# A change to a kernel

A Trainium2 kernel in Tile for eight cores. Each change is traced through the code before it is run; then its result is given, and at the end why.

## The inputs

From the reference program:

~~~python
D_MODEL = 1024
BATCH = 1
SEQ = 256
DEPTH = 1
CHUNK = 64
EPS = 1e-6
MLA_HEADS = D_MODEL // 128
MLA_NOPE = 64
MLA_ROPE = 32
MLA_V = 64
Q_LORA = D_MODEL // 4
KV_LORA = D_MODEL // 8
ROPE_THETA = 10000.0
Q_BLOCK = 128
CA_HEADS = D_MODEL // 128
CA_DIM = 64
CA_LEFT = 8
CA_BAND = (CA_LEFT + 1) * CHUNK
REL_MAX = 256
REL_SIZE = CHUNK + REL_MAX
MIX_WIDTH = MLA_HEADS * MLA_V + CA_HEADS * CA_DIM
IN_WIDTH = Q_LORA + KV_LORA + MLA_ROPE + 3 * CA_HEADS * CA_DIM
N_EXPERTS = 32
TOP_K = 4
D_EXPERT = D_MODEL
SWIGLU_LIMIT = 7.0
SWIGLU_ALPHA = 1.702
ROW_BLOCK = 256
kernel_name = 'hybrid_mla_chunkattn_moe'
_drawn_inputs = setup_float32
def setup_float32(seed: int = 0) -> dict:
    key = jax.random.key(0)
    ks = jax.random.split(key, 24)
    L, D, E, F = DEPTH, D_MODEL, N_EXPERTS, D_EXPERT
    nrm = lambda k, shape, s: jax.random.normal(k, shape, jnp.float32) * s
    gain = lambda k, shape: 1.0 + 0.02 * jax.random.normal(k, shape, jnp.float32)
    return {
        'x': nrm(ks[0], (BATCH, SEQ, D), 1.0),
        'c': nrm(ks[1], (BATCH, D), 1.0),
        'w_ada': nrm(ks[2], (L, D, 6 * D), D ** -0.5),
        'b_ada': nrm(ks[3], (L, 6 * D), 0.02),
        'g_pre_mix': gain(ks[4], (L, D)),
        'g_post_mix': gain(ks[5], (L, D)),
        'g_pre_ffn': gain(ks[6], (L, D)),
        'g_post_ffn': gain(ks[7], (L, D)),
        'w_in': nrm(ks[8], (L, D, IN_WIDTH), D ** -0.5),
        'g_q': gain(ks[9], (L, Q_LORA)),
        'w_qb': nrm(ks[10], (L, Q_LORA, MLA_HEADS * (MLA_NOPE + MLA_ROPE)), Q_LORA ** -0.5),
        'g_kv': gain(ks[11], (L, KV_LORA)),
        'w_kvb': nrm(ks[12], (L, KV_LORA, MLA_HEADS * (MLA_NOPE + MLA_V)), KV_LORA ** -0.5),
        'rel_bias': nrm(ks[13], (L, CA_HEADS, REL_SIZE), 0.5),
        'w_o': nrm(ks[14], (L, MIX_WIDTH, D), MIX_WIDTH ** -0.5),
        'w_router': nrm(ks[15], (L, D, E), D ** -0.5),
        'b_router': nrm(ks[16], (L, E), 0.01),
        'w_gu': nrm(ks[17], (L, E, D, 2 * F), D ** -0.5),
        'b_gu': nrm(ks[18], (L, E, 2 * F), 0.02),
        'w_down': nrm(ks[19], (L, E, F, D), F ** -0.5),
        'b_down': nrm(ks[20], (L, E, D), 0.02),
    }
def setup_float32(seed=0):
    import zlib
    import numpy as np
    out = dict(_drawn_inputs(seed))
    spreads = {}
    factors = {'g_post_ffn': 6.283, 'g_q': 3.543, 'b_gu': 6.095, 'b_down': 8.0}
    for name, (base, spread) in spreads.items():
        noise = np.random.default_rng([zlib.crc32(name.encode()), seed]).standard_normal(out[name].shape)
        drawn = base * np.exp(spread * noise) if base else spread * noise
        out[name] = __import__('jax').numpy.asarray(drawn.astype(out[name].dtype))
    for name, factor in factors.items():
        out[name] = (out[name] * factor).astype(out[name].dtype)
    return out
def setup_inputs():
    return {k: jnp.asarray(v).astype(jnp.bfloat16) for k, v in setup_float32(0).items()}
~~~

## The kernel

This version passes the check below. Parts that the changes do not touch are left out, as marked.

~~~python
import numpy as np
from concourse import bass, mybir
F32 = mybir.dt.float32
F16 = mybir.dt.float16
BF = mybir.dt.bfloat16
ALU = mybir.AluOpType
ACTF = mybir.ActivationFunctionType
AX = mybir.AxisListType
ET = mybir.EngineType
EPS = 1e-6
NS = 64
DEPTH = 3
WA, WB = 8, 3
def input_shard_spec():
    C = ("core_a", "core_b", "hbm")
    return {
        "w_ada": (None, None, C),
        "b_ada": (None, C),
        "rel_bias": (None, C, None),
        "w_qb": (None, None, C),
        "w_kvb": (None, None, C),
        "w_o": (None, None, C),
        "w_gu": (None, C, None, None),
        "b_gu": (None, C, None),
        "w_down": (None, C, None, None),
        "b_down": (None, C, None),
    }
def _tables():
    half = 16
    inv = 10000.0 ** (-np.arange(half, dtype=np.float64) / half)
    ang = np.arange(256, dtype=np.float64)[None, :] * inv[:, None]
    cos = np.concatenate([np.cos(ang)] * 2, 0)
    sin = np.concatenate([np.sin(ang)] * 2, 0)
    return np.concatenate([cos, sin], 0).astype(np.float32)
def kernel(tc, ins, outs):
    nc = tc.nc
    out = outs[0]
    G = [list(range(8))]
    V, S, T, P, SY = nc.vector, nc.scalar, nc.tensor, nc.gpsimd, nc.sync
    pid = nc.partition_id()
    from contextlib import ExitStack
    es = ExitStack()
    with es:
        cst = es.enter_context(tc.sbuf_pool(name="cst", bufs=1))
        wk = es.enter_context(tc.sbuf_pool(name="wk", bufs=1))
        wp = es.enter_context(tc.sbuf_pool(name="wp", bufs=1))
        esH = ExitStack()
        pH = esH.enter_context(tc.sbuf_pool(name="pH", bufs=1))
        esA = ExitStack()
        pA = esA.enter_context(tc.sbuf_pool(name="pA", bufs=1))
        def ct(shape, dt, name):
            return cst.tile(shape, dt, name=name)
        cur = [wk]
        OUT = {"ssx", "hT", "oT", "x", "xT", "gT", "modT", "rko", "go", "goT", "x1all", "g2", "e1", "aoall", "A2f", "r2", "r12", "bgT"}
        INA = {"cT", "wada", "bada", "gall", "xnT"}
        def wt(shape, dt, name):
            p = pH if name in ("hT", "xT") else wk if name in OUT else pA if name in INA else cur[0]
            return p.tile(shape, dt, name=name)
        identf = ct([128, 128], F32, "identf")
        P.memset(identf[:], 0.0)
        P.affine_select(out=identf[:], in_=identf[:], compare_op=ALU.not_equal, fill=1.0, base=0,
                        pattern=[[-1, 128]], channel_multiplier=1)
        identb = ct([128, 128], BF, "identb")
        V.tensor_copy(identb[:], identf[:])
        identh = ct([128, 128], F16, "identh")
# ... lines 66 to 75 left out
        P.affine_select(out=tri[:], in_=onesh[:], compare_op=ALU.is_gt, fill=0.0, base=0,
                        pattern=[[1, 128]], channel_multiplier=-1)
# ... lines 78 to 80 left out
        P.affine_select(out=selm[:], in_=onesf[0:48, :].rearrange("p (c t) -> p c t", t=16),
                        compare_op=ALU.is_equal, fill=0.0, base=-40, pattern=[[-1, 8], [0, 16]],
                        channel_multiplier=1)
        blk = ct([128, 8, 16], F32, "blk")
        t16 = ct([128, 8, 16], F32, "t16")
        P.affine_select(out=t16[:], in_=onesf[:].rearrange("p (c t) -> p c t", t=16), compare_op=ALU.is_equal,
                        fill=0.0, base=0, pattern=[[-16, 8], [-1, 16]], channel_multiplier=1)
        V.tensor_reduce(out=blk[:, 0, :], in_=t16[:].rearrange("p c t -> p t c"), axis=AX.X, op=ALU.add)
# ... lines 89 to 91 left out
        P.affine_select(out=skr[:], in_=onesh[0:64, 0:64], compare_op=ALU.is_equal, fill=0.0, base=0,
                        pattern=[[0, 2], [-1, 32]], channel_multiplier=1)
        skr2 = ct([64, 64], F16, "skr2")
        P.affine_select(out=skr2[:], in_=onesh[0:64, 0:64], compare_op=ALU.is_equal, fill=0.0, base=-32,
                        pattern=[[0, 2], [-1, 32]], channel_multiplier=1)
# ... lines 97 to 106 left out
        def rows(ap, n):
            return ap.rearrange("(k p) -> k p", p=128)
        stream = []
        def chain(i, depth):
            if len(stream) >= depth:
                tc.add_manual_dep(
                    i.ins,
                    stream[-depth].ins.name,
                    mybir.DependencyInfo(mybir.DependencyClass.Sync, mybir.DependencyReason.DATA),
                    reason="load depth",
                )
            stream.append(i)
        def ld(out, in_):
            chain(SY.dma_start(out=out, in_=in_), 5)
        cT = wt([128, 8], BF, "cT")
# ... lines 122 to 124 left out
        wada = wt([128, 8, 768], BF, "wada")
# ... lines 126 to 128 left out
        bada = wt([6, 128], BF, "bada")
# ... lines 130 to 148 left out
        BT = wt([128, 256], BF, "BT")
# ... lines 150 to 162 left out
        wr = wt([128, 8, 32], BF, "wr")
        ld(out=wr[:], in_=ins["w_router"][0].rearrange("(k p) n -> p k n", p=128))
        gall = wt([27, 128], BF, "gall")
        for r0, n, nm in ((0, 8, "g_pre_mix"), (8, 8, "g_pre_ffn"), (16, 8, "g_post_mix"), (24, 2, "g_q"), (26, 1, "g_kv")):
            P.dma_start(out=gall[r0 : r0 + n, :], in_=rows(ins[nm][0, :], n))
        brb = wt([128, 32], BF, "brb")
        brs = ins["b_router"][0, :]
        P.dma_start(out=brb[:], in_=bass.AP(brs.tensor, brs.offset, [[0, 128], [1, 32]]))
        gpf = ins["g_post_ffn"][0, :]
        gpo = wt([128, 128], BF, "gpo")
        P.dma_start(out=gpo[:], in_=bass.AP(gpf.tensor, gpf.offset, [[128, 8], [0, 16], [1, 128]]))
        bgr = wt([128, 128], BF, "bgr")
        V.memset(bgr[64:128, :], 0.0)
        P.dma_start(out=bgr[0:64, :], in_=ins["b_gu"][0].rearrange("e (m f) -> (e m) f", f=128))
        bdn = wt([4, 1024], BF, "bdn")
        P.dma_start(out=bdn[:], in_=ins["b_down"][0])
        wgu_t, wdn_t, parts = {}, {}, []
# ... lines 180 to 186 left out
        def weights(n, after=None):
            for _ in range(n):
                if not parts:
                    return
                kind, e, j, g, src = parts.pop(0)
                if kind == "gu":
                    if g == 0:
                        wgu_t[e, j] = wp.tile([128, 8, 2, 256], BF, tag="gu", bufs=11, name=f"gu{e}{j}")
                    i = SY.dma_start(out=wgu_t[e, j][:, :, g, :], in_=src)
                else:
                    wdn_t[e, j] = wp.tile([128, 2, 1024], BF, tag="dn", bufs=11, name=f"dn{e}{j}")
                    i = SY.dma_start(out=wdn_t[e, j][:], in_=src)
                if after is not None:
                    tc.add_manual_dep(
                        i.ins,
                        after.ins.name,
                        mybir.DependencyInfo(mybir.DependencyClass.Sync, mybir.DependencyReason.DATA),
                        reason="exchange first",
                    )
                chain(i, DEPTH)
# ... lines 207 to 215 left out
        cur[0] = pA
        xnT = wt([128, 8, 256], F32, "xnT")
        xT = wt([128, 8, 256], BF, "xT")
        modT = wt([128, 48], F32, "modT")
        e1 = wt([48, 128], F32, "e1")
        hT = wt([128, 8, 256], F16, "hT")
        gT = wt([128, 27], F32, "gT")
        A1 = wt([128, 8], F32, "A1")
        with tc.psum_pool(name="ps0", bufs=1) as ps:
# ... lines 225 to 234 left out
            pm = ps.tile([128, 6, 2], F32, name="pm")
# ... lines 236 to 241 left out
            pmr = ps.tile([6, 128], F32, name="pmr")
# ... lines 243 to 256 left out
            for t in range(2):
                pxt = ps.tile([128, 8, 128], BF, name="pxt", tag="pxt", bufs=2)
# ... lines 259 to 263 left out
                prb = ps.tile([128, 128], F32, name="prb", tag="prb", bufs=2)
# ... lines 265 to 269 left out
            pgl = ps.tile([128, 28], BF, name="pgl", tag="pgl")
            T.transpose(pgl[:, 0:27], gall[:], identb[0:27, 0:27])
            V.tensor_copy(gT[:], pgl[:, 0:27])
            pmt = ps.tile([128, 48], F32, name="pmt", tag="pmr")
# ... lines 274 to 282 left out
        esA.close()
        esB = ExitStack()
        cur[0] = esB.enter_context(tc.sbuf_pool(name="pB", bufs=1, reuse_waits="tile"))
        oT = wt([128, 256], F16, "oT")
        with tc.psum_pool(name="ps1", bufs=1, reuse_waits="tile") as ps:
            zkv = ps.tile([128, 2, 128], F32, name="zkv")
            zc = ps.tile([128, 2, 256], F32, name="zc")
# ... lines 290 to 309 left out
            zk = ps.tile([64, 256], F32, name="zk")
            for k in range(8):
                T.matmul(zk[:], lhsT=wkr[:, k, :], rhs=hT[:, k, :], start=(k == 0), stop=(k == 7))
            pq = ps.tile([128, 256], F32, name="pq", tag="pa", bufs=2)
# ... lines 314 to 319 left out
            pst = ps.tile([128, 2], F32, name="pst", tag="pst")
# ... lines 321 to 328 left out
            zqk = ps.tile([128, 256], F32, name="zqk")
# ... lines 330 to 333 left out
            pkt = ps.tile([128, 256], F16, name="pkt", tag="pa", bufs=2)
# ... lines 335 to 338 left out
            pk = ps.tile([128, 256], F32, name="pk", tag="pa", bufs=2)
# ... lines 340 to 346 left out
            zv = ps.tile([128, 2, 64], F32, name="zv")
# ... lines 348 to 351 left out
            pv = ps.tile([128, 2, 64], F32, name="pv", tag="pst")
# ... lines 353 to 358 left out
        with tc.psum_pool(name="ps2", bufs=1, reuse_waits="tile") as ps:
            pT = wt([128, 2, 2, 256], F16, "pT")
            po = ps.tile([128, 256], F32, name="po", tag="po")
            nm = wt([128, 2, 2], F32, "nm")
            sm = wt([128, 2, 2], F32, "sm")
            for t in range(2):
                w = 128 * (t + 1)
                ts_ = slice(t * 128, t * 128 + 128)
                for hd in (1, 0):
                    sp = ps.tile([128, 256], F32, name="sp", tag="sp", bufs=2)
# ... lines 369 to 386 left out
                    pp = ps.tile([128, 2, 128], F16, name="pp", tag="pp", bufs=2)
# ... lines 388 to 402 left out
            A2f = wt([128, 8], F32, "A2f")
            V.scalar_tensor_tensor(A2f[:], modT[:, 32:40], 1.0, gT[:, 8:16], ALU.add, ALU.mult)
            af = wt([128, 8], F32, "af")
            V.tensor_tensor(af[:], modT[:, 16:24], gT[:, 16:24], ALU.mult)
            aA = wt([128, 8], F32, "aA")
            V.tensor_tensor(aA[:], A2f[:], af[:], ALU.mult)
            dga = wt([128, 128], F32, "dga")
            V.tensor_scalar(dga[:], identf[:], af[:, bass.ds(pid, 1)], None, ALU.mult)
            pab = ps.tile([128, 128], F32, name="pab", tag="vec", bufs=2)
# ... lines 412 to 414 left out
            wru = wt([128, 32], F32, "wru")
            V.tensor_scalar(wru[:], wr[:, bass.ds(pid, 1), :].rearrange("p o e -> p (o e)"),
                            aA[:, bass.ds(pid, 1)], None, ALU.mult)
            wr2 = wt([128, 8, 32], F32, "wr2")
            V.tensor_tensor(wr2[:], wr[:], A2f[:].unsqueeze(2).to_broadcast([128, 8, 32]), ALU.mult)
            wrh = wt([128, 8, 64], F16, "wrh")
            V.tensor_copy(wrh[:, :, 0:32], wr2[:])
            V.tensor_tensor(wrh[:, :, 32:64], wr2[:], wrh[:, :, 0:32], ALU.subtract)
            pw = ps.tile([128, 2, 64], F32, name="pw", tag="vec", bufs=2)
# ... lines 424 to 427 left out
            W = wt([128, 2, 32], F32, "W")
            V.tensor_copy(W[:], pw[:, :, 0:32])
            V.tensor_tensor(W[:], pw[:, :, 32:64], W[:], ALU.add)
            wrf = wt([128, 8, 32], F32, "wrf")
            V.tensor_copy(wrf[:], wr[:])
            pc = ps.tile([128, 32], F32, name="pc", tag="vec", bufs=2)
            for k in range(8):
                T.matmul(pc[:], lhsT=modT[:, 24 + k : 25 + k].to_broadcast([128, 128]), rhs=wrf[:, k, :],
                         start=(k == 0), stop=(k == 7))
            Cb = wt([128, 32], F32, "Cb")
            V.tensor_tensor(Cb[:], pc[:], brb[:], ALU.add)
            pg2 = ps.tile([128, 128], F32, name="pg2", tag="vec", bufs=2)
# ... lines 440 to 446 left out
            po2 = ps.tile([128, 2, 128], F32, name="po2")
# ... lines 448 to 453 left out
            pot = ps.tile([128, 256], F32, name="pot", tag="po")
# ... lines 455 to 465 left out
            pu = ps.tile([128, 2, 32], F32, name="pu", tag="vec", bufs=2)
# ... lines 467 to 481 left out
            weights(len(parts), after=red)
            U = wt([128, 2, 32], F32, "U")
# ... lines 484 to 488 left out
            m2 = wt([128, 2], F32, "m2")
# ... lines 490 to 496 left out
            r12 = wt([128, 2], F32, "r12")
            V.tensor_tensor(r12[:], r1[:], r2[:], ALU.mult)
# ... lines 499 to 517 left out
            prk = ps.tile([128, 3, 32], F32, name="prk", tag="sp", bufs=2)
# ... lines 519 to 527 left out
            flg = ct([1, 16], mybir.dt.int32, "flg")
            cnt = ct([1, 6], F32, "cnt")
            V.tensor_copy(cnt[:, 0:4], prk[0:1, 2, bass.ds(pid * 4, 4)])
            V.tensor_tensor(cnt[:, 4:5], cnt[:, 0:1], cnt[:, 1:2], ALU.max)
            V.tensor_tensor(cnt[:, 5:6], cnt[:, 2:3], cnt[:, 3:4], ALU.max)
            V.tensor_scalar(flg[:, 0:6], cnt[:], 64.0, None, ALU.is_gt)
            V.tensor_scalar(flg[:, 8:12], cnt[:, 0:4], 128.0, None, ALU.is_gt)
# ... lines 535 to 543 left out
            pgt = ps.tile([4, 256], F16, name="pgt", tag="pp", bufs=2)
# ... lines 545 to 557 left out
        esH.close()
        wk2 = es.enter_context(tc.sbuf_pool(name="pD", bufs=1, reuse_waits="tile"))
        cur[0] = wk2
        CE = (ET.PE, ET.Activation, ET.DVE)
        with tc.psum_pool(name="ps3", bufs=1, reuse_waits="tile") as ps:
            def onehots(e0, ne, s0):
                n = ne * NS
                rb_ = rko[:, :, e0 : e0 + ne].unsqueeze(3).to_broadcast([128, 2, ne, NS])
                ib = iota[:, s0 : s0 + NS].unsqueeze(1).to_broadcast([128, ne, NS])
                eq = wk2.tile([128, 2, n], F16, name="eq", tag=f"eq{ne}", bufs=1)
                ohx = wk2.tile([128, 2, n], F16, name="ohx", tag=f"ohx{ne}", bufs=1)
                oha = wk2.tile([128, 2, n], F16, name="oha", tag=f"oha{ne}", bufs=1)
                pg = wk2.tile([128, 2, ne, 2, NS], F16, name="pg", tag=f"pg{ne}", bufs=1)
                for t in range(2):
                    V.tensor_tensor(eq[:, t, :].rearrange("p (e s) -> p e s", e=ne), ib, rb_[:, t], ALU.is_equal)
                    S.activation(out=ohx[:, t, :], in_=eq[:, t, :], func=ACTF.Copy, scale=r2[:, t : t + 1])
                    V.tensor_scalar(oha[:, t, :], eq[:, t, :], r12[:, t : t + 1], None, ALU.mult)
                for t in range(2):
                    for e in range(ne):
                        V.tensor_scalar(
                            pg[:, t, e, :, :],
                            eq[:, t, e * NS : (e + 1) * NS].unsqueeze(1).to_broadcast([128, 2, NS]),
                            go[:, t, e0 + e : e0 + e + 1], None, ALU.mult)
                return ohx, oha, pg
            def gather(ohx, oha, ne):
                n = ne * NS
                xe = wk2.tile([128, 8, n], F16, name="xe", tag=f"xe{ne}", bufs=1)
                for kk in range(8):
                    ks = slice(kk * 128, (kk + 1) * 128)
                    px = ps.tile([128, n], F32, name="px", tag="h", bufs=2)
                    for t in range(2):
                        T.matmul(px[:], lhsT=x[:, t, ks], rhs=ohx[:, t, :], start=(t == 0), stop=False)
                    for t in range(2):
                        T.matmul(px[:], lhsT=aoall[:, t, ks], rhs=oha[:, t, :], start=False, stop=(t == 1))
                    if kk % 2 == 0:
                        S.activation(out=xe[:, kk, :], in_=px[:], func=ACTF.Identity,
                                     scale=A2f[:, kk : kk + 1], bias=modT[:, 24 + kk : 25 + kk])
                    else:
                        V.tensor_scalar(xe[:, kk, :], px[:], A2f[:, kk : kk + 1], modT[:, 24 + kk : 25 + kk],
                                        ALU.mult, ALU.add)
                return xe
            def gates_T(pg, e, nm_, tag, bufs):
                pgp = ps.tile([128, 256], F16, name="pgp", tag="y", bufs=2)
                for t in range(2):
                    T.transpose(pgp[:, t * 128 : (t + 1) * 128], pg[:, t, e, :, :].rearrange("p a s -> p (a s)"),
                                identh[:])
                pgT = wk2.tile([128, 256], F16, name=nm_, tag=tag, bufs=bufs)
                S.copy(pgT[:], pgp[:])
                return pgT
            ohx, oha, pg = onehots(0, 4, 0)
            xe = gather(ohx, oha, 4)
            pgTs = [gates_T(pg, e, f"pgT{e}", f"pgT{e}", 1) for e in range(4)]
            acc = [ps.tile([128, 1024], F32, name=f"acc{t}") for t in range(2)]
# ... lines 611 to 614 left out
            def expert(e, xe, c0, pgT, last):
                py = ps.tile([128, 512], F32, name="py", tag="y", bufs=2)
                for j in range(4):
                    hp = ps.tile([128, 4, NS], F32, name="hp", tag="h", bufs=2)
                    gu = wgu_t[e, j]
                    for g in range(2):
                        for i in range(2):
                            m = e * 16 + g * 8 + j * 2 + i
                            T.matmul(hp[:, g * 2 + i, :], lhsT=bgr[:],
                                     rhs=identb[:, m : m + 1].to_broadcast([128, NS]), start=True, stop=False)
                            for k in range(8):
                                T.matmul(hp[:, g * 2 + i, :], lhsT=gu[:, k, g, i * 128 : (i + 1) * 128],
                                         rhs=xe[:, k, c0 : c0 + NS], start=False, stop=(k == 7))
                    gt = wk2.tile([128, 2, NS], F32, name="gt", tag="gt", bufs=2)
                    V.tensor_scalar(gt[:], hp[:, 0:2, :], 7.0, None, ALU.min)
                    th = wk2.tile([128, 2, NS], F32, name="thx", tag="thx", bufs=2)
                    S.activation(out=th[:], in_=gt[:], func=ACTF.Tanh, scale=0.851)
                    up = wk2.tile([128, 2, NS], F32, name="up", tag="up", bufs=2)
                    V.tensor_scalar(up[:], hp[:, 2:4, :], 7.0, -7.0, ALU.min, ALU.max)
                    V.scalar_tensor_tensor(gt[:], th[:], 1.0, gt[:], ALU.add, ALU.mult)
                    ac = wk2.tile([128, 2, NS], F16, name="ac", tag="ac", bufs=3)
                    V.scalar_tensor_tensor(ac[:], up[:], 1.0, gt[:], ALU.add, ALU.mult)
                    for i in range(2):
                        for n in range(2):
                            T.matmul(py[n * NS : (n + 1) * NS, :], lhsT=ac[:, i, :],
                                     rhs=wdn_t[e, j][:, i, n * 512 : (n + 1) * 512],
                                     start=(j == 0 and i == 0), stop=(j == 3 and i == 1))
                y = wk2.tile([128, 512], F16, name="y", tag="ysb", bufs=2)
                S.activation(out=y[:, 0:256], in_=py[:, 0:256], func=ACTF.Copy, scale=0.5)
                V.tensor_scalar(y[:, 256:512], py[:, 256:512], 0.5, None, ALU.mult)
                for t in range(2):
                    for n in range(2):
                        T.matmul(acc[t][:, n * 512 : (n + 1) * 512], lhsT=pgT[n * NS : (n + 1) * NS, t * 128 : (t + 1) * 128],
                                 rhs=y[n * NS : (n + 1) * NS, :], start=False, stop=last)
            def overflow(e, s0):
                ohx, oha, pg = onehots(e, 1, s0)
                xo = gather(ohx, oha, 1)
                expert(e, xo, 0, gates_T(pg, 0, "pgTo", "pgTo", 1), False)
            def overflow_pair(p):
                anyf = nc.values_load(flg[0:1, 4 + p : 5 + p], engines=CE, min_val=0, max_val=1)
                with tc.If(anyf > 0, preferred_fallthrough_block=True, label=f"pair{p}"):
                    for e in (2 * p, 2 * p + 1):
                        f1 = nc.values_load(flg[0:1, e : e + 1], engines=CE, min_val=0, max_val=1)
                        with tc.If(f1 > 0):
                            overflow(e, 64)
                            f2 = nc.values_load(flg[0:1, 8 + e : 9 + e], engines=CE, min_val=0, max_val=1)
                            with tc.If(f2 > 0):
                                overflow(e, 128)
                                overflow(e, 192)
            for p in range(2):
                tc.mark_branch_hint_location(f"pair{p}", "LikelyTaken", engines=CE)
                if p == 0:
                    expert(0, xe, 0, pgTs[0], False)
                    expert(1, xe, NS, pgTs[1], False)
                else:
                    expert(2, xe, 2 * NS, pgTs[2], False)
                overflow_pair(p)
            expert(3, xe, 3 * NS, pgTs[3], True)
            fs = wt([128, 2, 1024], BF, "fs")
            S.copy(fs[:, 0, :], acc[0][:])
            V.tensor_copy(fs[:, 1, :], acc[1][:])
            fr = wt([128, 8, 2, 128], BF, "fr")
# ... lines 677 to 683 left out
            pf = ps.tile([128, 256], F32, name="pf", tag="y", bufs=2)
# ... lines 685 to 694 left out
            pfs = ps.tile([128, 2], F32, name="pfs", tag="h", bufs=2)
# ... lines 696 to 702 left out
            fa = wt([128, 2, 1024], BF, "fa")
# ... lines 704 to 714 left out
~~~

## The check

Each version is built for the chip and then run in the instruction-level simulator with its race detector on. The run must end, and the outputs must be finite and agree with the reference within bounds. A version can fail by a data race, a semaphore race, a deadlock, NaN or inf, wrong values, a read of memory that it has not written, or a refusal by the build. The simulator fills memory that was never written with NaN and refuses most reads of bytes that still belong to an earlier tile. Tile gives a tile its slot at its first write; tiles of one tag take their slots in the order in which the code first writes them, while other ready work may be reordered; a deadlock over slots is found when the kernel is built. The race detector takes semaphore waits and drains, with what follows from them, as order. Queue order serves between TensorE's matmuls and transposes, except in the row-tile case below; on another engine it does not order a compute instruction's write after an earlier compute instruction's read, whatever the distance. It also counts as data races, when nothing orders them, two engines on one PSUM bank and 32-partition quadrant, reads included; two matmuls from different row tiles of one tiling mode into one bank and quadrant; and two Pool instructions in which different Q7 cores both read or both write the same 16 partitions, the cores being counted from each operand's start partition. A wait on an engine's compute instruction covers its earlier compute instructions. Most reads of SBUF or PSUM bytes last written under another tensor's name are refused, padding included.

## Change 1, to the kernel above

~~~diff
--- before.py
+++ after.py
@@ -8,7 +8,7 @@
 AX = mybir.AxisListType
 ET = mybir.EngineType
 EPS = 1e-6
-NS = 64
+NS = 128
 DEPTH = 3
 WA, WB = 8, 3
 def input_shard_spec():
@@ -44,17 +44,18 @@
         cst = es.enter_context(tc.sbuf_pool(name="cst", bufs=1))
         wk = es.enter_context(tc.sbuf_pool(name="wk", bufs=1))
         wp = es.enter_context(tc.sbuf_pool(name="wp", bufs=1))
-        esH = ExitStack()
-        pH = esH.enter_context(tc.sbuf_pool(name="pH", bufs=1))
+        esL = ExitStack()
+        pL = esL.enter_context(tc.sbuf_pool(name="pL", bufs=1))
         esA = ExitStack()
         pA = esA.enter_context(tc.sbuf_pool(name="pA", bufs=1))
         def ct(shape, dt, name):
             return cst.tile(shape, dt, name=name)
-        cur = [wk]
-        OUT = {"ssx", "hT", "oT", "x", "xT", "gT", "modT", "rko", "go", "goT", "x1all", "g2", "e1", "aoall", "A2f", "r2", "r12", "bgT"}
-        INA = {"cT", "wada", "bada", "gall", "xnT"}
+        cur = [pL]
+        OUT = {"modT", "rko", "go", "goT", "x1all", "g2", "A2f", "r2", "hx", "bgT", "bdn"}
+        INL = {"hT", "xT", "gT", "e1", "oT", "ssx", "bada"}
+        INA = {"cT", "wada", "gall", "xnT"}
         def wt(shape, dt, name):
-            p = pH if name in ("hT", "xT") else wk if name in OUT else pA if name in INA else cur[0]
+            p = wk if name in OUT else pL if name in INL else pA if name in INA else cur[0]
             return p.tile(shape, dt, name=name)
         identf = ct([128, 128], F32, "identf")
         P.memset(identf[:], 0.0)
@@ -165,17 +166,6 @@
         gall = wt([27, 128], BF, "gall")
         for r0, n, nm in ((0, 8, "g_pre_mix"), (8, 8, "g_pre_ffn"), (16, 8, "g_post_mix"), (24, 2, "g_q"), (26, 1, "g_kv")):
             P.dma_start(out=gall[r0 : r0 + n, :], in_=rows(ins[nm][0, :], n))
-        brb = wt([128, 32], BF, "brb")
-        brs = ins["b_router"][0, :]
-        P.dma_start(out=brb[:], in_=bass.AP(brs.tensor, brs.offset, [[0, 128], [1, 32]]))
-        gpf = ins["g_post_ffn"][0, :]
-        gpo = wt([128, 128], BF, "gpo")
-        P.dma_start(out=gpo[:], in_=bass.AP(gpf.tensor, gpf.offset, [[128, 8], [0, 16], [1, 128]]))
-        bgr = wt([128, 128], BF, "bgr")
-        V.memset(bgr[64:128, :], 0.0)
-        P.dma_start(out=bgr[0:64, :], in_=ins["b_gu"][0].rearrange("e (m f) -> (e m) f", f=128))
-        bdn = wt([4, 1024], BF, "bdn")
-        P.dma_start(out=bdn[:], in_=ins["b_down"][0])
         wgu_t, wdn_t, parts = {}, {}, []
         for e in range(4):
             gu_src = ins["w_gu"][0, e].rearrange("(k p) (g f) -> p k g f", p=128, g=2)
@@ -184,6 +174,10 @@
                 for g in range(2):
                     parts.append(("gu", e, j, g, gu_src[:, :, g, j * 256 : (j + 1) * 256]))
                 parts.append(("dn", e, j, 0, dn_src[:, 2 * j : 2 * j + 2, :]))
+        def wtile(shape, kind, e, j):
+            if 11 <= e * 4 + j < 13:
+                return cur[0].tile(shape, BF, name=f"{kind}{e}{j}")
+            return wp.tile(shape, BF, tag=kind, bufs=11, name=f"{kind}{e}{j}")
         def weights(n, after=None):
             for _ in range(n):
                 if not parts:
@@ -191,10 +185,10 @@
                 kind, e, j, g, src = parts.pop(0)
                 if kind == "gu":
                     if g == 0:
-                        wgu_t[e, j] = wp.tile([128, 8, 2, 256], BF, tag="gu", bufs=11, name=f"gu{e}{j}")
+                        wgu_t[e, j] = wtile([128, 8, 2, 256], "gu", e, j)
                     i = SY.dma_start(out=wgu_t[e, j][:, :, g, :], in_=src)
                 else:
-                    wdn_t[e, j] = wp.tile([128, 2, 1024], BF, tag="dn", bufs=11, name=f"dn{e}{j}")
+                    wdn_t[e, j] = wtile([128, 2, 1024], "dn", e, j)
                     i = SY.dma_start(out=wdn_t[e, j][:], in_=src)
                 if after is not None:
                     tc.add_manual_dep(
@@ -221,6 +215,7 @@
         hT = wt([128, 8, 256], F16, "hT")
         gT = wt([128, 27], F32, "gT")
         A1 = wt([128, 8], F32, "A1")
+        bgT = wt([128, 64], F32, "bgT")
         with tc.psum_pool(name="ps0", bufs=1) as ps:
             cf = wt([128, 8], F32, "cf")
             V.tensor_copy(cf[:], cT[:])
@@ -254,6 +249,16 @@
                 S.activation(out=junk[:], in_=x[:, t, :], func=ACTF.Square, accum_out=ssx[:, t : t + 1])
             P.tensor_scalar(msx[:], ssx[:], 1.0 / 1024, EPS, ALU.mult, ALU.add)
             P.tensor_tensor(rx[:], msx[:], mhalf[:, 0:2], ALU.pow)
+            brb = wt([128, 32], BF, "brb")
+            brs = ins["b_router"][0, :]
+            P.dma_start(out=brb[:], in_=bass.AP(brs.tensor, brs.offset, [[0, 128], [1, 32]]))
+            gpf = ins["g_post_ffn"][0, :]
+            gpo = wt([128, 128], BF, "gpo")
+            P.dma_start(out=gpo[:], in_=bass.AP(gpf.tensor, gpf.offset, [[128, 8], [0, 16], [1, 128]]))
+            bgr = wt([64, 128], BF, "bgr")
+            P.dma_start(out=bgr[:], in_=ins["b_gu"][0].rearrange("e (m f) -> (e m) f", f=128))
+            bdn = wt([4, 1024], BF, "bdn")
+            P.dma_start(out=bdn[:], in_=ins["b_down"][0])
             for t in range(2):
                 pxt = ps.tile([128, 8, 128], BF, name="pxt", tag="pxt", bufs=2)
                 for k in range(8):
@@ -280,6 +285,30 @@
                 else:
                     S.activation(out=hT[:, k, :], in_=xnT[:, k, :], func=ACTF.Identity,
                                  scale=A1[:, k : k + 1], bias=modT[:, k : k + 1])
+            A2f = wt([128, 8], F32, "A2f")
+            V.scalar_tensor_tensor(A2f[:], modT[:, 32:40], 1.0, gT[:, 8:16], ALU.add, ALU.mult)
+            af = pL.tile([128, 8], F32, name="af")
+            V.tensor_tensor(af[:], modT[:, 16:24], gT[:, 16:24], ALU.mult)
+            aA = pL.tile([128, 8], F32, name="aA")
+            V.tensor_tensor(aA[:], A2f[:], af[:], ALU.mult)
+            dga = pL.tile([128, 128], F32, name="dga")
+            V.tensor_scalar(dga[:], identf[:], af[:, bass.ds(pid, 1)], None, ALU.mult)
+            wru = pL.tile([128, 32], F32, name="wru")
+            V.tensor_scalar(wru[:], wr[:, bass.ds(pid, 1), :].rearrange("p o e -> p (o e)"),
+                            aA[:, bass.ds(pid, 1)], None, ALU.mult)
+            wr2 = pL.tile([128, 8, 32], F32, name="wr2")
+            V.tensor_tensor(wr2[:], wr[:], A2f[:].unsqueeze(2).to_broadcast([128, 8, 32]), ALU.mult)
+            wrh = pL.tile([128, 8, 64], F16, name="wrh")
+            V.tensor_copy(wrh[:, :, 0:32], wr2[:])
+            V.tensor_tensor(wrh[:, :, 32:64], wr2[:], wrh[:, :, 0:32], ALU.subtract)
+            shh = pL.tile([128, 2, 8], F16, name="shh")
+            V.tensor_copy(shh[:, 0, :], modT[:, 24:32])
+            V.tensor_tensor(shh[:, 1, :], modT[:, 24:32], shh[:, 0, :], ALU.subtract)
+            pbg = ps.tile([128, 64], BF, name="pbg", tag="pgl")
+            T.transpose(pbg[:], bgr[:], identb[0:64, 0:64])
+            V.tensor_copy(bgT[:], pbg[:])
+            bgv = bgT[:].rearrange("p (e g m) -> p e g m", e=4, g=2)
+            V.tensor_scalar(bgv[:, :, 1, :], bgv[:, :, 1, :], 1.0, None, ALU.add)
         esA.close()
         esB = ExitStack()
         cur[0] = esB.enter_context(tc.sbuf_pool(name="pB", bufs=1, reuse_waits="tile"))
@@ -400,26 +429,10 @@
             with tc.collective(replica_groups=G, shared_outs=[oall[:]], sems=1) as cc:
                 inc = cc.remote_dma_broadcast_einops(oall[:], oT[:], remote_sem=cc.sems[0], repeat="R p f -> S p R f")
                 cc.wait_inc(cc.sems[0], inc, acquire=[oall[:]])
-            A2f = wt([128, 8], F32, "A2f")
-            V.scalar_tensor_tensor(A2f[:], modT[:, 32:40], 1.0, gT[:, 8:16], ALU.add, ALU.mult)
-            af = wt([128, 8], F32, "af")
-            V.tensor_tensor(af[:], modT[:, 16:24], gT[:, 16:24], ALU.mult)
-            aA = wt([128, 8], F32, "aA")
-            V.tensor_tensor(aA[:], A2f[:], af[:], ALU.mult)
-            dga = wt([128, 128], F32, "dga")
-            V.tensor_scalar(dga[:], identf[:], af[:, bass.ds(pid, 1)], None, ALU.mult)
             pab = ps.tile([128, 128], F32, name="pab", tag="vec", bufs=2)
             T.matmul(pab[:], lhsT=onesf[:], rhs=dga[:], start=True, stop=True)
             abc = wt([128, 128], F32, "abc")
             V.tensor_copy(abc[:], pab[:])
-            wru = wt([128, 32], F32, "wru")
-            V.tensor_scalar(wru[:], wr[:, bass.ds(pid, 1), :].rearrange("p o e -> p (o e)"),
-                            aA[:, bass.ds(pid, 1)], None, ALU.mult)
-            wr2 = wt([128, 8, 32], F32, "wr2")
-            V.tensor_tensor(wr2[:], wr[:], A2f[:].unsqueeze(2).to_broadcast([128, 8, 32]), ALU.mult)
-            wrh = wt([128, 8, 64], F16, "wrh")
-            V.tensor_copy(wrh[:, :, 0:32], wr2[:])
-            V.tensor_tensor(wrh[:, :, 32:64], wr2[:], wrh[:, :, 0:32], ALU.subtract)
             pw = ps.tile([128, 2, 64], F32, name="pw", tag="vec", bufs=2)
             for t in range(2):
                 for k in range(8):
@@ -428,12 +441,11 @@
             W = wt([128, 2, 32], F32, "W")
             V.tensor_copy(W[:], pw[:, :, 0:32])
             V.tensor_tensor(W[:], pw[:, :, 32:64], W[:], ALU.add)
-            wrf = wt([128, 8, 32], F32, "wrf")
-            V.tensor_copy(wrf[:], wr[:])
             pc = ps.tile([128, 32], F32, name="pc", tag="vec", bufs=2)
             for k in range(8):
-                T.matmul(pc[:], lhsT=modT[:, 24 + k : 25 + k].to_broadcast([128, 128]), rhs=wrf[:, k, :],
-                         start=(k == 0), stop=(k == 7))
+                for hl in range(2):
+                    T.matmul(pc[:], lhsT=shh[:, hl, k : k + 1].to_broadcast([128, 128]), rhs=wr[:, k, :],
+                             start=(k == 0 and hl == 0), stop=(k == 7 and hl == 1))
             Cb = wt([128, 32], F32, "Cb")
             V.tensor_tensor(Cb[:], pc[:], brb[:], ALU.add)
             pg2 = ps.tile([128, 128], F32, name="pg2", tag="vec", bufs=2)
@@ -479,13 +491,15 @@
             sv = stall[:].rearrange("p r (t s) -> p t s r", t=2)
             sg = wt([128, 2, 3], F32, "sg")
             red = V.tensor_reduce(out=sg[:], in_=sv[:, :, 32:35, :], axis=AX.X, op=ALU.add)
-            weights(len(parts), after=red)
+            weights(33 - WA - WB, after=red)
             U = wt([128, 2, 32], F32, "U")
             for t in range(2):
                 V.tensor_reduce(out=U[:, t, :], in_=sv[:, t, 0:32, :], axis=AX.X, op=ALU.add)
             r1 = wt([128, 2], F32, "r1")
             P.tensor_scalar(r1[:], sg[:, :, 0], 1.0 / 1024, EPS, ALU.mult, ALU.add)
             P.tensor_tensor(r1[:], r1[:], mhalf[:, 0:2], ALU.pow)
+            hx = wt([128, 2, 1024], F16, "hx")
+            V.scalar_tensor_tensor(hx[:, 0, :], aoall[:, 0, :], r1[:, 0:1], x[:, 0, :], ALU.mult, ALU.add)
             m2 = wt([128, 2], F32, "m2")
             P.tensor_tensor(m2[:], sg[:, :, 2], r1[:], ALU.mult)
             P.tensor_tensor(m2[:], m2[:], sg[:, :, 1], ALU.add)
@@ -494,8 +508,10 @@
             r2 = wt([128, 2], F32, "r2")
             P.tensor_scalar(r2[:], m2[:], 1.0 / 1024, EPS, ALU.mult, ALU.add)
             P.tensor_tensor(r2[:], r2[:], mhalf[:, 0:2], ALU.pow)
-            r12 = wt([128, 2], F32, "r12")
-            V.tensor_tensor(r12[:], r1[:], r2[:], ALU.mult)
+            V.scalar_tensor_tensor(hx[:, 1, 0:512], aoall[:, 1, 0:512], r1[:, 1:2], x[:, 1, 0:512], ALU.mult, ALU.add)
+            hq = wt([128, 512], F16, "hq")
+            P.tensor_scalar(hq[:], aoall[:, 1, 512:1024], r1[:, 1:2], None, ALU.mult)
+            P.tensor_tensor(hx[:, 1, 512:1024], hq[:], x[:, 1, 512:1024], ALU.add)
             Lg = wt([128, 2, 32], F32, "Lg")
             for t in range(2):
                 V.scalar_tensor_tensor(W[:, t, :], U[:, t, :], r1[:, t : t + 1], W[:, t, :], ALU.mult, ALU.add)
@@ -525,13 +541,16 @@
             V.scalar_tensor_tensor(rk[:], prk[:, 0:2, :], 1.0, msk[:], ALU.add, ALU.mult)
             rko = wt([128, 2, 4], F32, "rko")
             V.tensor_scalar(rko[:], rk[:, :, bass.ds(pid * 4, 4)], -1.0, None, ALU.add)
-            flg = ct([1, 16], mybir.dt.int32, "flg")
-            cnt = ct([1, 6], F32, "cnt")
-            V.tensor_copy(cnt[:, 0:4], prk[0:1, 2, bass.ds(pid * 4, 4)])
-            V.tensor_tensor(cnt[:, 4:5], cnt[:, 0:1], cnt[:, 1:2], ALU.max)
-            V.tensor_tensor(cnt[:, 5:6], cnt[:, 2:3], cnt[:, 3:4], ALU.max)
-            V.tensor_scalar(flg[:, 0:6], cnt[:], 64.0, None, ALU.is_gt)
-            V.tensor_scalar(flg[:, 8:12], cnt[:, 0:4], 128.0, None, ALU.is_gt)
+            flg = ct([1, 2], mybir.dt.int32, "flg")
+            cnt = ct([1, 4], F32, "cnt")
+            fg = ct([1, 6], F32, "fg")
+            V.tensor_copy(cnt[:], prk[0:1, 2, bass.ds(pid * 4, 4)])
+            cv = cnt[:].rearrange("o (p e) -> o e p", e=2)
+            V.tensor_tensor(fg[:, 0:2], cv[:, 0, :], cv[:, 1, :], ALU.max)
+            V.tensor_scalar(fg[:, 0:2], fg[:, 0:2], 128.0, 4.0, ALU.is_gt, ALU.mult)
+            V.tensor_scalar(fg[:, 2:4], cv[:, 1, :], 64.0, 2.0, ALU.is_gt, ALU.mult)
+            V.scalar_tensor_tensor(fg[:, 2:4], cv[:, 0, :], 64.0, fg[:, 2:4], ALU.is_gt, ALU.add)
+            V.tensor_tensor(flg[:], fg[:, 0:2], fg[:, 2:4], ALU.max)
             for t in range(2):
                 V.scalar_tensor_tensor(ex[:, t, :], ex[:, t, :], 1.0, msk[:, t, :], ALU.mult, ALU.mult,
                                        accum_out=gs[:, t : t + 1])
@@ -555,9 +574,10 @@
                                                     rearrange="R (S t) h d -> S (R t) h d")
                 cc.wait_inc(cc.sems[0], i2, acquire=[x1all[:]])
         esC.close()
-        esH.close()
+        esL.close()
         wk2 = es.enter_context(tc.sbuf_pool(name="pD", bufs=1, reuse_waits="tile"))
         cur[0] = wk2
+        weights(len(parts))
         CE = (ET.PE, ET.Activation, ET.DVE)
         with tc.psum_pool(name="ps3", bufs=1, reuse_waits="tile") as ps:
             def onehots(e0, ne, s0):
@@ -566,29 +586,23 @@
                 ib = iota[:, s0 : s0 + NS].unsqueeze(1).to_broadcast([128, ne, NS])
                 eq = wk2.tile([128, 2, n], F16, name="eq", tag=f"eq{ne}", bufs=1)
                 ohx = wk2.tile([128, 2, n], F16, name="ohx", tag=f"ohx{ne}", bufs=1)
-                oha = wk2.tile([128, 2, n], F16, name="oha", tag=f"oha{ne}", bufs=1)
-                pg = wk2.tile([128, 2, ne, 2, NS], F16, name="pg", tag=f"pg{ne}", bufs=1)
+                pg = wk2.tile([128, 2, n], F16, name="pg", tag=f"pg{ne}", bufs=1)
                 for t in range(2):
                     V.tensor_tensor(eq[:, t, :].rearrange("p (e s) -> p e s", e=ne), ib, rb_[:, t], ALU.is_equal)
                     S.activation(out=ohx[:, t, :], in_=eq[:, t, :], func=ACTF.Copy, scale=r2[:, t : t + 1])
-                    V.tensor_scalar(oha[:, t, :], eq[:, t, :], r12[:, t : t + 1], None, ALU.mult)
                 for t in range(2):
                     for e in range(ne):
-                        V.tensor_scalar(
-                            pg[:, t, e, :, :],
-                            eq[:, t, e * NS : (e + 1) * NS].unsqueeze(1).to_broadcast([128, 2, NS]),
-                            go[:, t, e0 + e : e0 + e + 1], None, ALU.mult)
-                return ohx, oha, pg
-            def gather(ohx, oha, ne):
+                        es_ = slice(e * NS, (e + 1) * NS)
+                        V.tensor_scalar(pg[:, t, es_], eq[:, t, es_], go[:, t, e0 + e : e0 + e + 1], None, ALU.mult)
+                return ohx, pg
+            def gather(ohx, ne):
                 n = ne * NS
                 xe = wk2.tile([128, 8, n], F16, name="xe", tag=f"xe{ne}", bufs=1)
                 for kk in range(8):
                     ks = slice(kk * 128, (kk + 1) * 128)
                     px = ps.tile([128, n], F32, name="px", tag="h", bufs=2)
                     for t in range(2):
-                        T.matmul(px[:], lhsT=x[:, t, ks], rhs=ohx[:, t, :], start=(t == 0), stop=False)
-                    for t in range(2):
-                        T.matmul(px[:], lhsT=aoall[:, t, ks], rhs=oha[:, t, :], start=False, stop=(t == 1))
+                        T.matmul(px[:], lhsT=hx[:, t, ks], rhs=ohx[:, t, :], start=(t == 0), stop=(t == 1))
                     if kk % 2 == 0:
                         S.activation(out=xe[:, kk, :], in_=px[:], func=ACTF.Identity,
                                      scale=A2f[:, kk : kk + 1], bias=modT[:, 24 + kk : 25 + kk])
@@ -596,84 +610,93 @@
                         V.tensor_scalar(xe[:, kk, :], px[:], A2f[:, kk : kk + 1], modT[:, 24 + kk : 25 + kk],
                                         ALU.mult, ALU.add)
                 return xe
-            def gates_T(pg, e, nm_, tag, bufs):
-                pgp = ps.tile([128, 256], F16, name="pgp", tag="y", bufs=2)
+            def gates_T(pg, e, name):
+                pgp = ps.tile([NS, 256], F16, name="pgp", tag="y", bufs=2)
                 for t in range(2):
-                    T.transpose(pgp[:, t * 128 : (t + 1) * 128], pg[:, t, e, :, :].rearrange("p a s -> p (a s)"),
-                                identh[:])
-                pgT = wk2.tile([128, 256], F16, name=nm_, tag=tag, bufs=bufs)
-                S.copy(pgT[:], pgp[:])
-                return pgT
-            ohx, oha, pg = onehots(0, 4, 0)
-            xe = gather(ohx, oha, 4)
-            pgTs = [gates_T(pg, e, f"pgT{e}", f"pgT{e}", 1) for e in range(4)]
+                    T.transpose(pgp[:, t * 128 : (t + 1) * 128], pg[:, t, e * NS : (e + 1) * NS], identh[:])
+                g1 = wk2.tile([128, 256], F16, name=f"pgT{name}", tag=f"pgT{name}", bufs=1)
+                S.copy(g1[:], pgp[:])
+                if name == "o":
+                    return g1, None
+                gd = wk2.tile([128, 256], F16, name=f"pgD{name}", tag=f"pgD{name}", bufs=1)
+                S.copy(gd[0:64, :], pgp[0:64, :])
+                V.tensor_copy(gd[64:128, :], pgp[0:64, :])
+                return g1, gd
+            ohx, pg = onehots(0, 4, 0)
+            xe = gather(ohx, 4)
+            pgTs = [gates_T(pg, e, f"{e}") for e in range(4)]
             acc = [ps.tile([128, 1024], F32, name=f"acc{t}") for t in range(2)]
             for t in range(2):
                 for n in range(2):
                     T.matmul(acc[t][:, n * 512 : (n + 1) * 512], lhsT=goT[:, t * 128 : (t + 1) * 128],
                              rhs=bdn[:, n * 512 : (n + 1) * 512], start=True, stop=False)
-            def expert(e, xe, c0, pgT, last):
-                py = ps.tile([128, 512], F32, name="py", tag="y", bufs=2)
+            def expert(e, xe, c0, pgT, w, last):
+                half = w == 64
+                if half:
+                    py = [ps.tile([128, 512], F32, name="py", tag="y", bufs=2)]
+                else:
+                    py = [ps.tile([128, 512], F32, name=f"py{n}", tag="y", bufs=2) for n in range(2)]
                 for j in range(4):
-                    hp = ps.tile([128, 4, NS], F32, name="hp", tag="h", bufs=2)
+                    hp = ps.tile([128, 4, w], F32, name="hp", tag="h", bufs=2)
                     gu = wgu_t[e, j]
                     for g in range(2):
                         for i in range(2):
-                            m = e * 16 + g * 8 + j * 2 + i
-                            T.matmul(hp[:, g * 2 + i, :], lhsT=bgr[:],
-                                     rhs=identb[:, m : m + 1].to_broadcast([128, NS]), start=True, stop=False)
                             for k in range(8):
                                 T.matmul(hp[:, g * 2 + i, :], lhsT=gu[:, k, g, i * 128 : (i + 1) * 128],
-                                         rhs=xe[:, k, c0 : c0 + NS], start=False, stop=(k == 7))
-                    gt = wk2.tile([128, 2, NS], F32, name="gt", tag="gt", bufs=2)
-                    V.tensor_scalar(gt[:], hp[:, 0:2, :], 7.0, None, ALU.min)
-                    th = wk2.tile([128, 2, NS], F32, name="thx", tag="thx", bufs=2)
+                                         rhs=xe[:, k, c0 : c0 + w], start=(k == 0), stop=(k == 7))
+                    gt = wk2.tile([128, 2, w], F32, name="gt", tag="gt", bufs=2)
+                    up = wk2.tile([128, 2, w], F32, name="up", tag="up", bufs=2)
+                    th = wk2.tile([128, 2, w], F32, name="thx", tag="thx", bufs=2)
+                    ac = wk2.tile([128, 2, w], F16, name="ac", tag="ac", bufs=3)
+                    for i in range(2):
+                        m = e * 16 + j * 2 + i
+                        V.tensor_scalar(gt[:, i, :], hp[:, i, :], bgT[:, m : m + 1], 7.0, ALU.add, ALU.min)
                     S.activation(out=th[:], in_=gt[:], func=ACTF.Tanh, scale=0.851)
-                    up = wk2.tile([128, 2, NS], F32, name="up", tag="up", bufs=2)
-                    V.tensor_scalar(up[:], hp[:, 2:4, :], 7.0, -7.0, ALU.min, ALU.max)
+                    for i in range(2):
+                        m = e * 16 + 8 + j * 2 + i
+                        V.tensor_scalar(up[:, i, :], hp[:, 2 + i, :], bgT[:, m : m + 1], 8.0, ALU.add, ALU.min)
                     V.scalar_tensor_tensor(gt[:], th[:], 1.0, gt[:], ALU.add, ALU.mult)
-                    ac = wk2.tile([128, 2, NS], F16, name="ac", tag="ac", bufs=3)
-                    V.scalar_tensor_tensor(ac[:], up[:], 1.0, gt[:], ALU.add, ALU.mult)
+                    V.scalar_tensor_tensor(ac[:], up[:], -6.0, gt[:], ALU.max, ALU.mult)
                     for i in range(2):
                         for n in range(2):
-                            T.matmul(py[n * NS : (n + 1) * NS, :], lhsT=ac[:, i, :],
-                                     rhs=wdn_t[e, j][:, i, n * 512 : (n + 1) * 512],
+                            o = py[0][n * 64 : (n + 1) * 64, :] if half else py[n][:]
+                            T.matmul(o, lhsT=ac[:, i, :], rhs=wdn_t[e, j][:, i, n * 512 : (n + 1) * 512],
                                      start=(j == 0 and i == 0), stop=(j == 3 and i == 1))
-                y = wk2.tile([128, 512], F16, name="y", tag="ysb", bufs=2)
-                S.activation(out=y[:, 0:256], in_=py[:, 0:256], func=ACTF.Copy, scale=0.5)
-                V.tensor_scalar(y[:, 256:512], py[:, 256:512], 0.5, None, ALU.mult)
+                y = wk2.tile([128, 1024], F16, name="y", tag="ysb", bufs=2)
+                if half:
+                    S.activation(out=y[:, 0:256], in_=py[0][:, 0:256], func=ACTF.Copy, scale=0.5)
+                    V.tensor_scalar(y[:, 256:512], py[0][:, 256:512], 0.5, None, ALU.mult)
+                else:
+                    S.activation(out=y[:, 0:512], in_=py[0][:], func=ACTF.Copy, scale=0.5)
+                    V.tensor_scalar(y[:, 512:1024], py[1][:], 0.5, None, ALU.mult)
                 for t in range(2):
                     for n in range(2):
-                        T.matmul(acc[t][:, n * 512 : (n + 1) * 512], lhsT=pgT[n * NS : (n + 1) * NS, t * 128 : (t + 1) * 128],
-                                 rhs=y[n * NS : (n + 1) * NS, :], start=False, stop=last)
-            def overflow(e, s0):
-                ohx, oha, pg = onehots(e, 1, s0)
-                xo = gather(ohx, oha, 1)
-                expert(e, xo, 0, gates_T(pg, 0, "pgTo", "pgTo", 1), False)
-            def overflow_pair(p):
-                anyf = nc.values_load(flg[0:1, 4 + p : 5 + p], engines=CE, min_val=0, max_val=1)
-                with tc.If(anyf > 0, preferred_fallthrough_block=True, label=f"pair{p}"):
-                    for e in (2 * p, 2 * p + 1):
-                        f1 = nc.values_load(flg[0:1, e : e + 1], engines=CE, min_val=0, max_val=1)
-                        with tc.If(f1 > 0):
-                            overflow(e, 64)
-                            f2 = nc.values_load(flg[0:1, 8 + e : 9 + e], engines=CE, min_val=0, max_val=1)
-                            with tc.If(f2 > 0):
-                                overflow(e, 128)
-                                overflow(e, 192)
+                        o = acc[t][:, n * 512 : (n + 1) * 512]
+                        ts_ = slice(t * 128, (t + 1) * 128)
+                        if half:
+                            hs = slice(n * 64, (n + 1) * 64)
+                            T.matmul(o, lhsT=pgT[1][hs, ts_], rhs=y[hs, 0:512], start=False, stop=last)
+                        else:
+                            T.matmul(o, lhsT=pgT[0][:, ts_], rhs=y[:, n * 512 : (n + 1) * 512], start=False, stop=last)
+            def run(e, tier):
+                if tier == 256:
+                    oo, po_ = onehots(e, 1, NS)
+                    xo = gather(oo, 1)
+                    expert(e, xo, 0, gates_T(po_, 0, "o"), NS, False)
+                expert(e, xe, e * NS, pgTs[e], min(tier, NS), e == 3)
+            TIERS = [(64, 64), (128, 64), (64, 128), (128, 128), (256, 256)]
             for p in range(2):
-                tc.mark_branch_hint_location(f"pair{p}", "LikelyTaken", engines=CE)
-                if p == 0:
-                    expert(0, xe, 0, pgTs[0], False)
-                    expert(1, xe, NS, pgTs[1], False)
-                else:
-                    expert(2, xe, 2 * NS, pgTs[2], False)
-                overflow_pair(p)
-            expert(3, xe, 3 * NS, pgTs[3], True)
-            fs = wt([128, 2, 1024], BF, "fs")
+                idx = {
+                    en: nc.values_load(flg[0:1, p : p + 1], engines=(en,), min_val=0, max_val=4) for en in CE
+                }
+                tc.switch_hint(idx, 5, f"pair{p}")
+                for a in tc.Switch(idx, 5, hint=f"pair{p}"):
+                    run(2 * p, TIERS[a][0])
+                    run(2 * p + 1, TIERS[a][1])
+            fs = wp.tile([128, 2, 1024], BF, tag="gu", bufs=11, name="fs")
             S.copy(fs[:, 0, :], acc[0][:])
             V.tensor_copy(fs[:, 1, :], acc[1][:])
-            fr = wt([128, 8, 2, 128], BF, "fr")
+            fr = wp.tile([128, 8, 2, 128], BF, tag="gu", bufs=11, name="fr")
             with tc.collective(replica_groups=G, shared_outs=[fr[:]], sems=1) as cc:
                 inc = 0
                 for h in range(2):
@@ -700,7 +723,7 @@
             fo = wt([128, 2, 128], BF, "fo")
             for h in range(2):
                 V.scalar_tensor_tensor(fo[:, h, :], ff[:, h, :], rf[:, h : h + 1], x1all[:, h, :], ALU.mult, ALU.add)
-            fa = wt([128, 2, 1024], BF, "fa")
+            fa = wp.tile([128, 2, 1024], BF, tag="gu", bufs=11, name="fa")
             with tc.collective(replica_groups=G, shared_outs=[fa[:]], sems=1) as cc:
                 inc = 0
                 for h in range(2):
~~~

### Trace

1. Hunks in order.
 - `NS` becomes 128.
 - Pool `pH` becomes `pL`. `cur` starts at `pL`; `OUT` shrinks and `INL` is new.
 - The loads of `brb`, `gpo`, `bgr` and `bdn` move from before `cur[0] = pA` into the `ps0` block.
 - `wtile` sends weight indices 11 and 12 to `cur[0]`.
 - `bgT` is new, and the mixing scalars move into `ps0`, most as explicit `pL.tile`.
 - The `pc` matmul splits the shift into high and low halves.
 - `weights` is split into `33 - WA - WB` parts and a remainder.
 - `hx` replaces `x`, `aoall` and `r12`.
 - The flags become one index per pair.
 - `onehots`, `gather`, `gates_T` and `expert` are resized, and `Switch` replaces `If`.
 - `fs`, `fr` and `fa` take tag `gu`.

2. Weights. Four experts with four j give 16 tile pairs and 48 parts. If the unprinted calls take WA=8 and WB=3, then 22 more make 33, which is indices 0 to 10 exactly: 11 slots per tag. The remaining 15 parts are indices 11 to 15. Indices 11 and 12 go to `pD`; 13, 14 and 15 (e3, j1 to j3) take the slots of e0, j0 to j2. Those are read only in pair 0's switch, and index 13 is first read in pair 1's. No cycle there. `fs` and `fr` then take slots of e0 j3 and e1 j0, also finished after pair 0.

3. PSUM in `ps3`. `px` at n=512 F32 is 2 KiB, one bank. `hp` at [128,4,128] F32 is also one bank. Tag `h` has two, tag `y` two, and `acc0` and `acc1` two each: eight in all. Can `py0` and `py1` both be live? They take both `y` slots, freed by the two `y` copies. In tier 256 `pgp` is copied out before them. It closes on `bufs=2`.

4. Row tiles. At w=64, `pgT[1][hs, ts_]` puts n=0 on rows 0–63 into the first bank of `acc[t]` and n=1 on rows 64–127 into the second. One bank never sees both 64-row tiles. Full-K matmuls are another tiling mode, ordered by queue. The two 64-column outputs into `py[0]` lie in separate quadrants, so one `start` does not clear the other's bits; the Trainium skill's PSUM page makes the zero region bank by written quadrants.

5. `gates_T`. `gd[64:128]` copies slots 0–63 again, and the w=64 path reads exactly both halves. ScalarE and VectorE read one `pgp` bank; Tile orders a same-bank pair within a tensor. For "o", `None` is returned, but that call uses w=NS, which reads only `pgT[0]`.

6. Flags. `cv[:, 0, :]` is counts 0 and 2, `cv[:, 1, :]` counts 1 and 3. The index is 1 for the first above 64, 2 for the second, 3 for both, 4 for any above 128. `TIERS[1]` is (128, 64) and `TIERS[2]` is (64, 128), which agree. `onehots(e, 1, NS)` reads `iota[:, 128:256]`; the passing code already read up to 256. Tier 256 adds slots 128–255 and then the base 128. `stop` falls on the last call for e=3.

7. Arithmetic. The up half of `bgT` gets +1; min 8 then max -6 equals the clip to ±7 plus one. `m` is e·16 + g·8 + j·2 + i, matching the `(e m)` rows. Previously x·r2 + ao·r1·r2; now (x + ao·r1)·r2. The two Pool instructions for `hq` start at one partition, so each core rereads what it wrote itself. `shh` high plus low restores the shift closely.

8. Pools of moved names. `brb = wt([128, 32], BF, "brb")` now stands inside `ps0`. Which pool does `wt` give? "brb" is in none of `OUT`, `INL` and `INA`, so it is `cur[0]`. The last printed assignment before it is `cur[0] = pA`, ahead of `xnT`. So `brb` and `gpo` are in `pA`. In the old position `cur[0]` was still `wk`, which lived to the end. `bdn` was added to `OUT`, and `af`, `wru` and `shh` name `pL` outright; `brb` and `gpo` got neither.

9. Who reads them, and when? `esA.close()` ends `pA` before `ps1`. In `ps2` stands `V.tensor_tensor(Cb[:], pc[:], brb[:], ALU.add)`, unchanged. So `brb` is read after its pool closed and after `pB` opened over the same bytes. `gpo`'s reader is not printed; it probably lies by `pg2`. `bgr` is read by the `pbg` transpose before the close, so it is safe.

10. What follows from that read? Tile makes a release per tile that depends on all its accessors. A `pB` tile over `brb`'s bytes must wait for that release, with `reuse_waits="tile"`. The release needs `Cb`. `Cb` needs `pc`, a third tile of tag `vec` with two slots, so it needs `pab` read into `abc`, itself a `pB` tile, or `pw` read into `W`. `ps2` also reuses banks of `ps1`, whose readers fill `pB` tiles. If any such tile lies over `brb`, it waits for `Cb` while `Cb` waits for it: a cycle over space, found at build. Were the release placed at the close instead, a `pB` write would replace `brb`, and the read would meet another tile's bytes.

11. Must the bytes coincide? In `pA`, `wada` takes 12,288 bytes and `xnT` 8,192, so `brb` may lie some 20 KiB in. `pB` and `pC` hold the attention tiles, `oall`, `aoall`, `wrf`'s successors and more; most shapes are left out. A correction: `wrf` is removed and `wr2` and `wrh` are in `pL`, so `pB` shrank by several KiB. Overlap is likely but not shown.

12. Other moved names. `x` now defaults to `pL` if it is allocated early, and its last printed read, for `hx`, precedes `esL.close()`. `hx`, `r2`, `A2f`, `bgT` and `bdn` are in `wk`. `gT` and `e1` in `pL` outlive `ps2`.

13. Weighing. The arithmetic, banks and weight slots hold. The fault is `brb` in the closed `pA`. The likeliest first form is a wait cycle between `brb`'s release and the `pB` tiles over it, found at build; next a refused read of another tile's bytes. A pass would need the late read to meet untouched bytes. The forecast is a deadlock.

Verdict before the run: it deadlocks (chance of passing: 22 in 100).

### Result

The version deadlocked.

~~~text
concourse.bass_interp.DeadlockException: Deadlock detected!
Core 0, ins I-393, BassTilePoolBoundary (release boundary of pool pA) from kernel.py::312 deadlocked waiting for instruction I-640, InstTensorTensor from kernel.py::450 to complete in instruction I-393
Core 0, ins I-393, BassTilePoolBoundary (release boundary of pool pA) from kernel.py::312 deadlocked waiting for instruction I-644, InstTensorTensor from kernel.py::454 to complete in instruction I-393
Core 0, ins I-393, BassTilePoolBoundary (release boundary of pool pA) from kernel.py::312 deadlocked waiting for instruction I-6158, BassTileRelease from test.py::544 to start in instruction I-393
Core 0, ins I-393, BassTilePoolBoundary (release boundary of pool pA) from kernel.py::312 deadlocked waiting for instruction I-6157, BassTileRelease from test.py::544 to start in instruction I-393
Core 0, ins I-394, BassTilePoolBoundary (alloc boundary of pool pB) from kernel.py::314 deadlocked waiting for instruction I-393, BassTilePoolBoundary (release boundary of pool pA) from kernel.py::312 to start in instruction I-394
Core 0, ins I-439, InstActivation from kernel.py::331 deadlocked waiting for instruction I-394, BassTilePoolBoundary (alloc boundary of pool pB) from kernel.py::314 to complete in instruction I-439
Core 0, ins I-440, InstActivation from kernel.py::331 deadlocked waiting for instruction I-394, BassTilePoolBoundary (alloc boundary of pool pB) from kernel.py::314 to complete in instruction I-440
Core 0, ins I-440, InstActivation from kernel.py::331 deadlocked waiting for instruction I-439, InstActivation from kernel.py::331 to start in instruction I-440
Core 0, ins I-441, InstTensorScalarPtr from kernels/kernel
~~~

## Trying a fix

Steps 8 to 10 found it. The release boundary of `pA` (I-393, `esA.close()`) waits for I-640, the read of `brb` into `Cb`, and for I-644 on a left-out line, likely `gpo`'s reader. The alloc boundary of `pB`, I-394, waits for I-393. Both tiles need the longer-lived `pL`.

~~~diff
--- before.py
+++ after.py
@@ -53,5 +53,5 @@
         cur = [pL]
         OUT = {"modT", "rko", "go", "goT", "x1all", "g2", "A2f", "r2", "hx", "bgT", "bdn"}
-        INL = {"hT", "xT", "gT", "e1", "oT", "ssx", "bada"}
+        INL = {"hT", "xT", "gT", "e1", "oT", "ssx", "bada", "brb", "gpo"}
         INA = {"cT", "wada", "gall", "xnT"}
         def wt(shape, dt, name):
~~~

`wt` now places `brb` and `gpo` in `pL`, which closes only after `ps2`, so the release of `pA` waits for no instruction that needs `pB`. The loads stay where the change put them. `pL` grows by 64 and 256 bytes per partition, while `pA` shrinks by as much. The remaining risks are the space total beside `pB`, and a later fault in the switch or the reused `gu` slots, which the deadlock may have hidden. A pass is likelier than not. Chance of passing: 77 in 100.

The patched version passed the check.

The run confirms that with `brb` and `gpo` in `pL` the version builds and agrees with the reference; the patched version was not run on a chip. The patch cures the fault and gives up no part of the change. "Both tiles need the longer-lived `pL`" is too strong: adding the names to `OUT`, hence `wk`, would also outlive the reads, though no run tested that. `gpo`'s reader was a guess at a left-out line.

## Why change 1 failed

The message shows the rule: `pB`'s alloc boundary waits for `pA`'s release boundary, which waits for every access to the tiles of `pA`, however late in the code. A tile of `pA` with an access that itself waits for `pB`'s boundary therefore closes a cycle. The printed part of the message ends before it shows the way from that boundary to I-640. From the code it is inferred: `Cb`, like `W` and `abc` before it, takes its pool from `cur[0]` after `pB` has opened, and its read of `brb` follows work on such tiles. Before the change `cur = [wk]` held when `brb` and `gpo` were allocated, and `wk` stays open to the end.

On a chip. The build stops while the instructions are being ordered, so no program exists and nothing reaches a chip.

The trace in hindsight. The forecast of the trace was right. Steps 8 and 9 decided it: the pool that `wt` returns for the moved names, and the late read set against `esA.close()`.

Step 10, "If any such tile lies over `brb`", and step 13, "the `pB` tiles over it", place the wait on the wrong thing: the message puts it between the boundaries of the two pools and names no overlapping tile. Which `pB` tile lies over `brb`, step 11's byte question, is thereby not what decides the case. Step 13's "A pass would need the late read to meet untouched bytes" falls with it, and so does step 10's alternative of a release at the close: the boundary stands at `esA.close()` and itself waits for the late reads.

Guesses over left-out lines were `abc` as "itself a `pB` tile" (step 10), "`pB` shrank by several KiB" (step 11, which does not count `aoall`, newly out of `OUT`, against the shrinkage), and `gpo`'s reader near `pg2` (step 9), which the message likely confirms. The pass of the patched version shows that the check finds no second fault behind the deadlock.

To carry over. When an allocation that takes its pool from a current-pool variable is moved, resolve which pool it now gets, then check that no access to the tile, however late in the code, waits for the boundary of the pool that opens after that one closes, directly or through other work.
